# A change to a kernel

A Trainium2 kernel in raw Bass. Each change is traced through the code before it is run; then its result is given, and at the end why.

## The inputs

From the reference program:

~~~python
D_MODEL = 1024
BATCH = 1
SEQ = 512
DEPTH = 2
GRID_W = 64
CTX_LEN = 256
FOUR_GROUPS = 4
FOUR_GC = D_MODEL // 8
FOUR_WIDTH = FOUR_GROUPS * FOUR_GC
NA_HEADS = 8
NA_HEAD_DIM = D_MODEL // 16
NA_WIDTH = NA_HEADS * NA_HEAD_DIM
NA_WIN_ROWS = 8
NA_WIN_COLS = 16
POOL_SIZES = (2, 4, 8, 16)
POOL_GC = D_MODEL // len(POOL_SIZES)
MLP_HIDDEN = 4 * D_MODEL
N_MOD = 6
RMS_EPS = 1e-6
N_EVEN = (DEPTH + 1) // 2
N_ODD = DEPTH // 2
DEPTH_2 = 1
ATTN_HEAD_DIM = 64
ATTN_Q_HEADS = 16
ATTN_KV_HEADS = 2
ATTN_GROUP = ATTN_Q_HEADS // ATTN_KV_HEADS
ATTN_WIDTH = ATTN_Q_HEADS * ATTN_HEAD_DIM
ATTN_KV_WIDTH = ATTN_KV_HEADS * ATTN_HEAD_DIM
WINDOW = 128
ATTN_BLOCK = 128
HGRN_EXPAND = 128
HGRN_HEADS = D_MODEL // HGRN_EXPAND
HGRN_K = HGRN_EXPAND
HGRN_V = D_MODEL // HGRN_HEADS
HGRN_KEY_WIDTH = HGRN_HEADS * HGRN_K
HGRN_WIDTH = HGRN_HEADS * HGRN_V
CHUNK = 64
FFN_HIDDEN = -(-(8 * D_MODEL) // (3 * 256)) * 256
EPS = 1e-6
NEG_INF = -1e30
IN_WIDTH = sum(IN_SPLITS)
def setup_inputs(seed=0):
    out = dict(first_inputs(seed))
    for name, value in second_inputs(seed + 1).items():
        if name != "x":
            out[name + "_2"] = value
    return out
def setup_inputs(seed=0):
    import zlib
    import numpy as np
    out = dict(_drawn_inputs(seed))
    spreads = {}
    factors = {'norm1_g': 5.946,
     'q_norm_g': 8.0,
     'k_norm_g': 8.0,
     'rpb': 8.0,
     'norm_mix_g_2': 4.952,
     'b_in_2': 8.0,
     'attn_sinks_2': 58.927,
     'hgrn_lb_logits_2': 8.0,
     'hgrn_norm_g_2': 8.0,
     'norm_ffn_g_2': 3.247}
    for name, (base, spread) in spreads.items():
        noise = np.random.default_rng([zlib.crc32(name.encode()), seed]).standard_normal(out[name].shape)
        drawn = base * np.exp(spread * noise) if base else spread * noise
        out[name] = __import__('jax').numpy.asarray(drawn.astype(out[name].dtype))
    for name, factor in factors.items():
        out[name] = (out[name] * factor).astype(out[name].dtype)
    return out
~~~

## The kernel

This version passes the check below. Parts that the changes do not touch are left out, as marked.

~~~python
from contextlib import ExitStack
import numpy as np
import concourse.bass as bass
from concourse import mybir
F32 = mybir.dt.float32
F32R = mybir.dt.float32r
ALU = mybir.AluOpType
ACT = mybir.ActivationFunctionType
AX_X = mybir.AxisListType.X
P = 128
D = 1024
KC = D // P
S = 512
# ... lines 14 to 18 left out
KB = 1024
# ... lines 20 to 25 left out
FG = 4
RAW = 4
PLAN = [("v", 2), ("k", 2), ("q", 2), ("f", 2), ("wout", 4), ("mlp0", 32), ("pool", 4), ("mlp1", 32),
# ... lines 29 to 33 left out
BLOCKS = _at
NORM = {"x": 0, "ctx": 1, "mlp0": 2, "pool": 3, "mlp1": 4, "mix2": 5, "ffn": 6, "final": 7}
H_FROM = {"mlp0": FIRST["wout"], "pool": FIRST["mlp0"] + 28, "mix2": FIRST["mlp1"] + 28,
          "ffn": FIRST["wout2"], "final": FIRST["ffn"] + 30}
# ... lines 38 to 44 stand in the diff
HG_HEADS = 8
def build_program(nc, t):
    es = ExitStack()
    with es:
        def sem(name):
            return es.enter_context(nc.semaphore(name))
        base = 16512
        def at(name, shape, dt, offset):
            return nc.alloc_sbuf_tensor_at(name, shape, dt, offset=base + offset)
        o = 0
        h = at("h", [P, KC, S], F32, o); o += 16 * KB
        uh = at("uh", [P, KC, S], F32R, o); o += 16 * KB
        ul = at("ul", [P, KC, S], F32R, o); o += 16 * KB
# ... lines 58 to 63 left out
        A = o
        o += 92 * KB
        con = at("con", [P, C_END + 3], F32, o); o += 1568
        vec = at("vec", [P, V_END + 5], F32, o); o += 640
        bmod = at("bmod", [P, 96], F32, o); o += 384
        modc = at("modc", [P, 96], F32, o); o += 384
# ... lines 70 to 75 left out
        rc = at("rc", [P, 2, 4], F32, o); o += 32
# ... lines 77 to 85 left out
        fT = at("fT", [P, 4, S], F32, A + 24 * KB)
# ... lines 87 to 92 left out
        w4 = at("w4", [P, FG, P], F32, A + 61 * KB)
        uch = at("uch", [P, KC, L], F32R, A + 72 * KB)
        ucl = at("ucl", [P, KC, L], F32R, A + 64 * KB)
        dftc = at("dftc", [P, 2, S], F32, A + 64 * KB)
        dfts = at("dfts", [P, 2, S], F32, A + 68 * KB)
        ff = at("ff", [P, FG, 2, S // 2], F32, A + 72 * KB)
        sc = at("sc", [P, 3, 2, S], F32, A + 68 * KB)
        pT = at("pT", [P, 2, 2, S], F32, A + 80 * KB)
        sq = at("sq", [P, 2, S], F32, A + 80 * KB)
        tt = at("tt", [P, 2, S], F32, A + 84 * KB)
        ysb = at("ysb", [P, 2, 4, P], F32, A + 80 * KB)
        cw = at("cw", [P, FG, 2 * P], F32, A + 84 * KB)
        sqs0 = at("sqs0", [P, S], F32, A + 88 * KB)
# ... lines 106 to 111 stand in the diff
        ml = at("ml", [P, KC, S], F32R, A + 48 * KB)
        rsb = at("rsb", [P, S], F32, A + 78 * KB)
        ccol = at("ccol", [P, 2], F32, A + 77 * KB)
        r1 = at("r1", [P, 2, S], F32, A + 64 * KB)
        v1 = at("v1", [P, 2, S], F32, A + 68 * KB)
        band = at("band", [P, 3, FG, 144], F32, A)
        zt = at("zt", [P, FG, 4, BC], F32, A + 16 * KB)
# ... lines 119 to 154 left out
        bank = [nc.alloc_psum_tensor(f"bank{i}", [P, S], F32) for i in range(8)]
        raw_full = [sem(f"raw_full{i}") for i in range(RAW)]
        split_hi, split_lo = sem("split_hi"), sem("split_lo")
        bank_full = [sem(f"bank_full{i}") for i in range(4)]
        bank_free = [sem(f"bank_free{i}") for i in range(4)]
        c_in, const_in, x_in, ctx_in = sem("c_in"), sem("const_in"), [sem(f"x_in{i}") for i in range(2)], sem("ctx_in")
        modf_in = [sem(f"modf_in{i}") for i in range(8)]
        mraw_full = [sem(f"mraw_full{i}") for i in range(2)]
        macc, mcol_full, mcol_used = sem("macc"), sem("mcol_full"), sem("mcol_used")
        csil_ready, csilp_zero, csilp_ready, x_added, c_added, rows_full, rows_copied, mod0_full, mod0_ready, gx_ready = (
            sem("csil_ready"), sem("csilp_zero"), sem("csilp_ready"), sem("x_added"), sem("c_added"), sem("rows_full"), sem("rows_copied"),
            sem("mod0_full"), sem("mod0_ready"), sem("gx_ready"))
        sq_summed, sq_ready, sq_added, sum_full, root_ready, rstd_ready, rms_full = (
# ... lines 168 to 173 stand in the diff
        v_copied, vwin_in, tab_in, dft_in, w4_in = (
            sem("v_copied"), sem("vwin_in"), sem("tab_in"), sem("dft_in"), sem("w4_in"))
        hsq_ready, hsum_full, hroot_ready, hrstd_ready, hn_done = (
            sem("hsq_ready"), sem("hsum_full"), sem("hroot_ready"), sem("hrstd_ready"), sem("hn_done"))
        f_folded, cw_full, cw_ready, y_full, y_ready, four_full, four_hi, four_lo = (
            sem("f_folded"), sem("cw_full"), sem("cw_ready"), sem("y_full"), sem("y_ready"),
            sem("four_full"), sem("four_hi"), sem("four_lo"))
        tm_zero, tm_half, tm_ready, s_full, smax, p_exp, p_recip, p_norm = (
            sem("tm_zero"), sem("tm_half"), sem("tm_ready"), sem("s_full"), sem("smax"),
            sem("p_exp"), sem("p_recip"), sem("p_norm"))
        pt_full, pt_copied, o_full, o_hi, o_lo = sem("pt_full"), sem("pt_copied"), sem("o_full"), sem("o_hi"), sem("o_lo")
        square_ready, a_hi, a_lo = sem("square_ready"), sem("a_hi"), sem("a_lo")
        band_in, yp_full, yp_free = sem("band_in"), sem("yp_full"), sem("yp_free")
        b2_in, lb_ready, akv_ready = sem("b2_in"), sem("lb_ready"), sem("akv_ready")
        s2_full, smax2, sink_in, p2_exp, p2_recip, p2_norm = (
            sem("s2_full"), sem("smax2"), sem("sink_in"), sem("p2_exp"), sem("p2_recip"), sem("p2_norm"))
        pt2_full, pt2_copied, o2_full, o2_hi, o2_lo = sem("pt2_full"), sem("pt2_copied"), sem("o2_full"), sem("o2_hi"), sem("o2_lo")
        merged_ready, ga_open = sem("merged_ready"), sem("ga_open")
        GB_GATE = (gq0, sg, gq2, gq3)
        hg_in, att_zero = sem("hg_in"), sem("att_zero")
        q_sig, f_sig, k_done, f_lin, f_log = sem("q_sig"), sem("f_sig"), sem("k_done"), sem("f_lin"), sem("f_log")
        cum_ready, diff_ready, ex_done, qd_done, kd_done, qb_done, kr_done = (
            sem("cum_ready"), sem("diff_ready"), sem("ex_done"), sem("qd_done"), sem("kd_done"), sem("qb_done"), sem("kr_done"))
        krt_full, krt_copied, att_full, att_done, upd_full, st_done, oh_full = (
            sem("krt_full"), sem("krt_copied"), sem("att_full"), sem("att_done"), sem("upd_full"), sem("st_done"), sem("oh_full"))
        osq_ready, osum_full, oroot_ready, orstd_ready, on_ready, on_gated, yh_ready = (
            sem("osq_ready"), sem("osum_full"), sem("oroot_ready"), sem("orstd_ready"), sem("on_ready"), sem("on_gated"), sem("yh_ready"))
        y_hi, y_lo, m_hi, m_lo = sem("y_hi"), sem("y_lo"), sem("m_hi"), sem("m_lo")
        gs_ready, gz_ready, zv_ready, z_hi, z_lo, out_ready = (
            sem("gs_ready"), sem("gz_ready"), sem("zv_ready"), sem("z_hi"), sem("z_lo"), sem("out_ready"))
        out_done = sem("out_done")
# ... lines 205 to 209 left out
        ident = con[:, C_ID:C_ID + P]
        ones_h = con[:, C_ONH:C_ONH + P]
        ones_v = con[:, C_ONV:C_ONV + P]
        sel = con[:, C_SEL:C_SEL + 2]
        one_col = con[:, C_ONE:C_ONE + 1]
        eps_col = con[:, C_EPS:C_EPS + 1]
        epsq_col = con[:, C_EPSQ:C_EPSQ + 1]
        def f32(x):
            return x.bitcast(F32)
# ... lines 219 to 226 left out
        def chunks_of(b, per=0):
# ... lines 228 to 252 left out
        def added(name):
            return 6 * (NORM[name] - 2 - (NORM[name] > NORM["mlp1"]))
        def norm_sqs(name):
            return sqs0 if name == "ctx" else sqs1
        def norm_banks(name):
# ... lines 258 to 263 stand in the diff
            return bank[0] if MOD_EARLY <= 2 * p < MOD_MID else bank[7]
        def mod_part(m):
            if MOD_EARLY <= m < MOD_MID:
                return (mmid0, mmid1)[m % 2][:]
# ... lines 268 to 270 left out
        def plain_gain(name, k):
# ... lines 272 to 274 left out
            return vec[:, c:c + 1]
# ... lines 276 to 302 left out
        def _(sp):
# ... lines 304 to 308 left out
            def load_mod(m, q=0, per=0):
                if m < 2 and not per:
                    sp.wait_ge(mod0_full, 8)
                else:
                    mod_summed(sp, m - 2, q, per)
                if m == MOD_EARLY:
                    wait_block(sp, 7)
                sp.dma_start(mod_part(m), t["w_modr"][count(m, q, per)]).then_inc(mraw_full[m % 2], 16)
            sp.dma_start(craw[:], t["c_cols"]).then_inc(c_in, 16)
            sp.dma_start(con[:, 0:C_END], t["consts"]).then_inc(const_in, 16)
            sp.dma_start(vec[:, 0:V_END], t["vecs"]).then_inc(const_in, 16)
# ... lines 320 to 331 left out
            for b in range(8):
# ... lines 333 to 345 left out
                if b == 5:
                    sp.wait_ge(ctx_full, 4)
                    sp.dma_start(dftc[:], t["dftc"]).then_inc(dft_in, 16)
                    sp.dma_start(dfts[:], t["dfts"]).then_inc(dft_in, 16)
# ... lines 350 to 355 left out
            for m in range(MOD_EARLY, MOD_MID):
                load_mod(m)
            sp.wait_ge(y_full, FG)
# ... lines 359 to 362 left out
            for m in range(MOD_MID, MOD0):
                load_mod(m)
            m0 = FIRST["mlp0"]
            with sp.Fori(0, 4) as q:
                for j in range(8):
# ... lines 368 to 375 stand in the diff
                if g == 0:
                    wait_block(sp, FIRST["pool"] - 1)
                    sp.dma_start(band[:], t["band"]).then_inc(band_in, 16)
            b0 = FIRST["mlp1"]
# ... lines 380 to 414 left out
        def _(act):
            def split(b, q=0, per=0, part=None):
                s = b % RAW
                nk = chunks_of(b, per)
                if part == 1:
                    act.activation(wh[:, b % 2, nk // 2:nk], raw[:, s, nk // 2:nk], ACT.Copy).then_inc(split_hi, 1)
# ... lines 421 to 430 left out
                act.activation(wh[:, b % 2, 0:nk], raw[:, s, 0:nk], ACT.Copy).then_inc(split_hi, 1)
            def squares(name, src, ks, n=S):
                i = NORM[name]
                for k in ks:
# ... lines 435 to 439 left out
                    act.activation(sq[:, k % 2, 0:n], src[:, k, :], ACT.Square).then_inc(sq_ready, 1)
            def plain_highs(name, ks):
                for k in ks:
# ... lines 443 to 445 left out
                    act.activation(plain(name)[0][:, k, :], h[:, k, :], ACT.Identity, scale=plain_gain(name, k)).then_inc(xhi_ready, 1)
            def statistics(name, ks):
                for k in ks:
                    squares(name, h, (k,))
                    if name in EARLY:
                        plain_highs(name, (k,))
# ... lines 452 to 458 stand in the diff
                    if beside is not None and k in (2, 3):
                        split(beside, part=k - 2)
                    if between is not None and k == 6:
# ... lines 462 to 465 left out
                    if shift is None:
                        ins = act.activation(hi[:, k, :], tt[:, k % 2, 0:n], ACT.Copy)
                    else:
                        ins = act.activation(hi[:, k, :], tt[:, k % 2, 0:n], ACT.Identity, bias=shift(k))
# ... lines 470 to 473 left out
            for k in range(KC):
                h_wait(act, "x", k)
                act.activation(sqx[:, k, :], h[:, k, :], ACT.Square).then_inc(sq_ready, 1)
            split(0)
            root("x")
            def rows_out(u):
                act.wait_ge(rows_full, u + 1)
                act.activation(modrow[:, u % 2, :], bank[4 + u % 2][:, 0:2 * P], ACT.Copy).then_inc(rows_copied, 1)
            def squares_ctx(ks):
                for k in ks:
                    h_wait(act, "ctx", k)
                    act.activation(sqc[:, k, :], ctxT[:, k, :], ACT.Square).then_inc(sq_ready, 1)
            rows_out(0)
            for k in range(KC):
                act.wait_ge(t_ready, k + 1)
                act.activation(uh[:, k, :], tt[:, k % 2, :], ACT.Identity, bias=mx[:, k, 0, 0:1]).then_inc(uhi_ready, 1)
# ... lines 490 to 499 left out
            def hn_square(i):
# ... lines 501 to 503 left out
                act.activation(sq[:, i % 2], hn_place(i)[0], ACT.Square).then_inc(hsq_ready, 1)
            def hn_root(i):
# ... lines 506 to 508 left out
                if HN[i][0] == "q":
                    act.activation(tt[:, i % 2], bank[6][:], ACT.Sqrt, bias=epsq_col, scale=float(DH)).then_inc(hroot_ready, 1)
                else:
                    act.activation(tt[:, i % 2], bank[6][:], ACT.Sqrt, bias=eps_col).then_inc(hroot_ready, 1)
            for b in range(8):
                if b:
                    split(b + 1)
                if b in (1, 2):
                    act.wait_ge(ctx_full, b)
                    act.activation(vc[:, :, BC * (b - 1):BC * b], bank[3 + b][:].rearrange("p (a n) -> p a n", a=2), ACT.Copy).then_inc(ctx_free, 1)
# ... lines 519 to 521 left out
                for half in range(2):
# ... lines 523 to 529 left out
                    if b < 2:
                        act.wait_ge(bank_full[bi], used(b) + 1)
                        act.activation(vnat[:, 2 * half:2 * half + 2, BC * b:BC * b + BC],
                                       bank[bi][:].rearrange("p (a n) -> p a n", a=2), ACT.Copy).then_inc(bank_free[bi], 1)
                    if b >= 6:
                        act.wait_ge(bank_full[bi], used(b) + 1)
# ... lines 536 to 548 stand in the diff
                    act.wait_ge(smax, 2 * i + e + 1)
                    act.activation(x, x, ACT.Exp, scale=-1.0, bias=stat[:, 3 + 10 * (i % 2), e:e + 1],
                                   accum_out=stat[:, 7 + 10 * (i % 2), e:e + 1]).then_inc(p_exp, 1)
            def copy_pt(i):
                if i >= 2:
                    act.wait_ge(o_full, i - 1)
                for e in range(2):
                    act.wait_ge(pt_full, 2 * i + e + 1)
                    act.activation(pT[:, i % 2, e, :], bank[6 + e][:], ACT.Copy).then_inc(pt_copied, 1)
            def o_high(hp):
                act.wait_ge(o_full, 4 * hp + 4)
                if hp == 0:
                    mod_summed(act, MOD_MID - 1)
                act.activation(uh[:, 4 + hp, :].rearrange("p (r w c) -> p w r c", r=ROWS, c=QC),
                               bank[2 + hp % 2][:].rearrange("p (w r c) -> p w r c", r=ROWS, c=QC), ACT.Copy).then_inc(o_hi, 1)
# ... lines 564 to 579 left out
            def mlp(layer, after):
                b0 = FIRST[f"mlp{layer}"]
                def group(q, last=False, first=False):
                    for j in range(8):
                        for half in range(2 if j < 4 else 0):
                            bi, m = bank_of(b0 + j, half), 2 * j + half
                            if first and j == 0:
# ... lines 587 to 589 left out
                                act.activation(r1[:, m % 2], tt[:, half], ACT.Relu, bias=ccol[:, half:half + 1]).then_inc(first_done, 1)
# ... lines 591 to 614 left out
            def pool_out(g):
                for half in range(2):
                    bi = bank_of(b0 + g, half)
                    act.wait_ge(bank_full[bi], used(b0 + g) + 1)
                    act.activation(zt[:, g, 2 * half:2 * half + 2, :], bank[bi][:].rearrange("p (a n) -> p a n", a=2), ACT.Copy).then_inc(bank_free[bi], 1)
# ... lines 620 to 623 left out
            for k in range(KC):
                h_wait(act, "mlp1", k)
                act.wait_ge(sum_full, NORM["mlp1"]) if k < 2 else act.wait_ge(sq_summed, k - 1)
                act.activation(sq[:, k % 2], h[:, k, :], ACT.Square).then_inc(sq_ready, 1)
# ... lines 628 to 634 left out
            for j in range(5):
                for half in range(2 if j < 4 else 1):
                    bi = bank_of(b0 + j, half)
                    out, col = (aqT[:, 2 * j + half, :], V_BQ + 2 * j + half) if j < 4 else (akT[:], V_BK)
                    if j == 0:
                        act.wait_ge(bank_free[bi], used(b0) + 1)
                        act.activation(out, tt[:, half], ACT.Identity, bias=vec[:, col:col + 1]).then_inc(first_done, 1)
                        continue
                    act.wait_ge(bank_full[bi], used(b0 + j) + 1)
                    act.activation(out, bank[bi][:], ACT.Identity, bias=vec[:, col:col + 1]).then_inc(bank_free[bi], 1)
# ... lines 645 to 811 left out
        def _(pool):
# ... lines 813 to 838 left out
            def fold(g):
                b = 6 + g // 2
                pool.wait_ge(bank_free[bank_of(b, g % 2)], used(b) + 1)
                up, down = fT[:, g, 1:256], fT[:, g, 511:256:-1]
                pool.tensor_copy(ff[:, g, 0, 0:1], fT[:, g, 0:1])
                pool.tensor_tensor(ff[:, g, 0, 1:256], up, down, ALU.add)
                pool.tensor_tensor(ff[:, g, 1, 1:256], up, down, ALU.subtract).then_inc(f_folded, 1)
# ... lines 846 to 858 left out
            for i, (hp, w) in enumerate(PAIRS):
# ... lines 860 to 863 left out
                for e in range(2):
                    if i >= 2:
                        pool.wait_ge(smax, 2 * (i - 2) + e + 1)
                    pool.tensor_tensor(tm[:, i % 2, e, 0:256].rearrange("p (j c) -> p j c", c=WIN),
                                       tab[:, ROWS * (2 * hp + e):ROWS * (2 * hp + e) + ROWS, TOFF[w]:TOFF[w] + WIN],
                                       mask[:, TMASK[w], :].rearrange("p (j c) -> p j c", c=WIN), ALU.add).then_inc(tm_ready, 1)
# ... lines 870 to 909 left out
        def _(pe):
# ... lines 911 to 914 left out
            def product(b, xh, xl, q=0, per=0, nk=KC, ready=None, after=None):
                pe.wait_ge(split_lo, count(b, q, per) + 1)
                order = [(k, half) for k in range(nk) for half in range(2)] if ready else [(k, half) for half in range(2) for k in range(nk)]
                for k, half in order:
                    bi = bank_of(b, half)
                    if k == 0 and (per or b >= 2):
                        pe.wait_ge(bank_free[bi], used(b, q, per))
                    if ready and not half:
                        ready(k)
                    w = slice(P * half, P * half + P)
                    last = passes(bank[bi][:], wh[:, b % 2, k, w], wl[:, b % 2, k, w], xh[:, k, :], xl[:, k, :], k == 0, k == nk - 1)
                    if k == nk - 1:
                        last.then_inc(bank_full[bi], 1)
                        if after:
                            after(half)
            def normed(name):
                return lambda k: pe.wait_ge(ulo_ready, 8 * NORM[name] + k + 1)
            def product_by_token(b, first=0, nk=KC, ready=None):
                pe.wait_ge(split_lo, b + 1)
                for half in range(2):
# ... lines 935 to 937 left out
                    for a in range(2):
                        tok = slice(P * (2 * half + a), P * (2 * half + a) + P)
                        for k in range(nk):
                            if ready and half == 0 and a == 0:
                                ready(first + k)
                            last = passes(bank[bi][:, BC * a:BC * a + BC], uh[:, first + k, tok], ul[:, first + k, tok], wh[:, b % 2, k, :], wl[:, b % 2, k, :], k == 0, k == nk - 1)
                    last.then_inc(bank_full[bi], 1)
# ... lines 945 to 959 stand in the diff
                        pe.matmul(sums_[:, a:a + 1], norm_sqs(name)[:, P * a:P * a + P], ones_v[:, 0:1], start=(a == 0), stop=False, skip_group_check=True)
                    pe.wait_ge(sq_ready, 8 * i + 8)
                    for a in range(n // P):
                        last = pe.matmul(sums_[:, a:a + 1], sq[:, 1, P * a:P * a + P], ones_v[:, 0:1], start=False, stop=(a == n // P - 1), skip_group_check=True)
                last.then_inc(sum_full, 1)
            def norm_spread(name, n=S):
# ... lines 966 to 972 stand in the diff
                if name not in ("x", "ctx"):
                    keep_clock(2)
                norm_spread(name, n)
                if name not in ("x", "ctx"):
                    keep_clock(8)
            def first_product(name, b):
                def ready(k):
# ... lines 980 to 984 left out
                product(b, *plain(name), ready=ready)
            def mod_columns(p, q=0, per=0):
                if per or p:
                    pe.wait_ge(mcol_used, p + per // 2 * q if per else p)
                mod_summed(pe, 2 * p + 1, q, per)
                for a in range(4):
                    last = pe.matmul(mod_bank(p)[:, a:a + 1], acc[:, p % 2, P * a:P * a + P], one_col, start=True, stop=True)
                last.then_inc(mcol_full, 1)
# ... lines 993 to 1031 left out
            def head_sum(i):
# ... lines 1033 to 1035 left out
                pe.matmul(bank[6][:], ones_h, sq[:, i % 2], start=True, stop=True).then_inc(hsum_full, 1)
# ... lines 1037 to 1067 left out
            def beside(b):
                def after(half):
# ... lines 1070 to 1099 left out
            def fourier_y(g):
                if g == 0:
# ... lines 1102 to 1105 left out
                    pe.wait_ge(mcol_used, MOD_EARLY // 2)
# ... lines 1107 to 1110 left out
                for part in range(2):
                    for a in range(2):
                        o = 2 * P * part + P * a
                        last = pe.matmul(y[:, o:o + P], ff[:, g, part, P * a:P * a + P], cw[:, g, P * part:P * part + P], start=True, stop=True)
                        if part and not a:
                            pe.matmul(y[0:1, o:o + P], fT[:, g, 256:257], cw[:, g, 0:P], start=True, stop=True)
                last.then_inc(y_full, 1)
            def fourier_out(g):
# ... lines 1119 to 1128 stand in the diff
                if g < FG - 1:
                    fourier_y(g + 1)
# ... lines 1131 to 1137 stand in the diff
                if i == 0:
                    pe.wait_ge(four_lo, 4)
                    for n in range(len(HN)):
                        hn_wait_done(pe, n)
                elif i == 1:
                    pe.wait_ge(mcol_used, MOD_MID // 2)
# ... lines 1144 to 1154 left out
            def turn(i):
                if i == 0:
                    pe.wait_ge(y_ready, FG)
# ... lines 1158 to 1164 left out
            def values(i):
# ... lines 1166 to 1168 left out
                if w == 0 and hp >= 2:
                    pe.wait_ge(o_lo, hp - 1)
# ... lines 1171 to 1188 left out
                    for k in range(KC):
                        last = pe.matmul(bank[4][:, half:half + 1], raw[:, b % RAW, k, P * half:P * half + P], mod(0, 3, k), start=(k == 0), stop=(k == KC - 1))
                last.then_inc(ccol_full, 1)
# ... lines 1192 to 1200 stand in the diff
                    for j in range(8):
                        if first and j == 0:
                            first_product("mlp0", b0)
                        elif j < 4:
                            product(b0 + j, uh, ul, q, 8, ready=normed(f"mlp{layer}") if j == (1 if first else 0) else None)
                        else:
                            product(b0 + j, ah, al, q, 8,
                                    ready=(lambda k: pe.wait_ge(a_lo, SQ0 + 32 * layer + k + 1 + 8 * q)) if j == 4 else None)
                        if layer == 0 and j in ((2, 4, 6) if first else (1, 3, 5)):
                            mod_columns(MOD0 // 2 + (j - 1) // 2, q, 6)
# ... lines 1211 to 1220 left out
            for m in range(KC):
# ... lines 1222 to 1229 left out
                for i in range(4):
                    lo, hi = max(0, P * i - 8), min(S, P * i + P + 8)
                    kind = 0 if i == 0 else 2 if i == 3 else 1
                    r = lo - (P * i - 8)
# ... lines 1234 to 1239 stand in the diff
            first_product("mix2", b0)
            for j in range(1, 4):
                product(b0 + j, uh, ul, ready=normed("mix2") if j == 1 else None)
            def half_and_half(b, first_by_token, q=0, per=0):
# ... lines 1244 to 1313 left out
            for j in range(4, 8):
                product(FIRST["ga"] + j, ah, al, ready=(lambda k: pe.wait_ge(o2_lo, k + 1)) if j == 4 else None)
# ... lines 1316 to 1352 left out
            def out_sum(n):
                pe.wait_ge(osq_ready, n + 1)
                pe.matmul(bank[4][:], ones_v, osq[:], start=True, stop=True).then_inc(osum_full, 1)
# ... lines 1356 to 1383 left out
            for j in range(2, 8):
                if j < 4:
                    product(FIRST["gb"] + j, uh, ul)
                else:
                    product(FIRST["gb"] + j, ah, al, ready=(lambda k: pe.wait_ge(y_lo, k + 1)) if j == 4 else None)
            for j in range(4):
                product(FIRST["wout2"] + j, uh, ul, ready=(lambda k: pe.wait_ge(m_lo, k + 1)) if j == 0 else None)
            b0 = FIRST["ffn"]
            first_product("ffn", b0)
            for q in range(2):
                for j in range(1 - q, 12):
                    if j < 8:
                        product(b0 + 12 * q + j, uh, ul, ready=normed("ffn") if not q and j == 1 else None)
                    else:
                        product(b0 + 12 * q + j, ah, al, ready=(lambda k: pe.wait_ge(z_lo, k + 1 + 8 * q)) if j == 8 else None)
            for j in range(10):
                if j < 6:
                    product(b0 + 24 + j, uh, ul)
                else:
                    product(b0 + 24 + j, ah, al, nk=6, ready=(lambda k: pe.wait_ge(z_lo, 16 + k + 1)) if j == 6 else None)
            normalise("final")
        @block.vector
        def _(dve):
            def norm_factor(name, n=S):
                i, c = NORM[name], n // P
# ... lines 1409 to 1415 stand in the diff
                dve.tensor_tensor(mx[:, u], bank[4 + u % 2][:, 2 * P:2 * P + 4].rearrange("p (e a) -> p e a", a=2), b.to_broadcast([P, 2, 2]), ALU.add).then_inc(mod0_ready, 1)
                dve.wait_ge(mod0_ready, u + 1)
                out = gm[:, 0:2, :].rearrange("p a k -> p (a k)")[:, 2 * u:2 * u + 2]
                dve.scalar_tensor_tensor(out, mx[:, u, 1], 1.0, vec[:, V_G1 + u:V_G1 + u + 1].to_broadcast([P, 2]), ALU.add, ALU.mult).then_inc(gx_ready, 1)
                dve.wait_ge(gx_ready, u + 1)
            def norm(name, src, gain, shift, hi, lo, n=S):
                i, rms = NORM[name], norm_banks(name)[1]
                dve.wait_ge(rms_full, i + 1)
                def scaled(k):
                    if k >= 2:
                        dve.wait_ge(ulo_ready, 8 * i + k - 1)
                    dve.scalar_tensor_tensor(tt[:, k % 2, 0:n], src[:, k, :], gain(k), rms[:, 0:n], ALU.mult, ALU.mult).then_inc(t_ready, 1)
# ... lines 1428 to 1441 left out
                for k in range(KC + 1):
                    if k < KC:
                        scaled(k)
                    if k == 0 and name in EARLY:
                        dve.tensor_copy(rsb[:], rms[:]).then_inc(rsb_ready, 1)
                    if k:
                        low(k - 1)
            def plain_lows(name, ks):
                hi, lo = plain(name)
                for k in ks:
                    dve.wait_ge(xhi_ready, 8 * EARLY[name] + k + 1)
                    dve.scalar_tensor_tensor(lo[:, k, :], h[:, k, :], plain_gain(name, k), f32(hi[:, k, :]), ALU.mult, ALU.subtract).then_inc(xlo_ready, 1)
            def first_scale(name, b):
                for half in range(2):
                    bi = bank_of(b, half)
                    dve.wait_ge(bank_full[bi], used(b) + 1)
                    if half == 0:
                        dve.wait_ge(rsb_ready, EARLY[name] + 1)
                        dve.wait_ge(ulo_ready, 8 * NORM[name] + 8)
                    dve.tensor_tensor(tt[:, half], bank[bi][:], rsb[:], ALU.mult).then_inc(bank_free[bi], 1)
            def gain_of(n, scale, g):
                dve.scalar_tensor_tensor(gm[:, n, :], scale, 1.0, g, ALU.add, ALU.mult).then_inc(gain_ready, 1)
                dve.wait_ge(gain_ready, n - 1)
            def mod_sum(m, q=0, per=0):
                n, p = (4 * m + 4 * per * q, m // 2 + per // 2 * q) if per else (4 * m, m // 2)
                a, part, k0 = acc[:, m // 2 % 2], mod_part(m), 4 * (m % 2)
                dve.wait_ge(mraw_full[m % 2], 16 * (m // 2 + 1) + 8 * per * q if per else 16 * (m // 2 + 1))
                if m % 2 == 0:
                    if per and m == MOD0:
                        dve.wait_ge(mcol_full, p)
                    elif m >= 4:
                        dve.wait_ge(mcol_full, p - 1)
                    dve.tensor_scalar(a, part[:, 0], csil[:, 0, 0:1], None, ALU.mult).then_inc(macc, 1)
                for k in range(1 - m % 2, 4):
                    dve.wait_ge(macc, n + k)
                    dve.scalar_tensor_tensor(a, part[:, k], csil[:, k0 + k, 0:1], a, ALU.mult, ALU.add).then_inc(macc, 1)
            def mod_store(p, q=0, per=0):
                dve.wait_ge(mcol_full, p + 1 + per // 2 * q if per else p + 1)
                c = 16 + 4 * p
                if per:
                    c = c + 2 * per * q
                    out, b = modc[:, bass.ds(c, 4)], bmod[:, bass.ds(c, 4)]
                else:
                    out, b = modc[:, c:c + 4], bmod[:, c:c + 4]
                dve.tensor_tensor(out, mod_bank(p)[:, 0:4], b, ALU.add).then_inc(mcol_used, 1)
# ... lines 1487 to 1491 left out
            for k in range(1, KC):
                dve.wait_ge(sq_ready, k + 1)
                if k > 1:
                    dve.wait_ge(x_added, k - 1)
                dve.tensor_tensor(sqx[:, k, :], sqx[:, k - 1, :], sqx[:, k, :], ALU.add).then_inc(x_added, 1)
# ... lines 1497 to 1501 left out
            def hn_scale(i):
                src, free, out = hn_place(i)
                dve.wait_ge(hroot_ready, i + 1)
                dve.reciprocal(tt[:, i % 2], tt[:, i % 2]).then_inc(hrstd_ready, 1)
                dve.wait_ge(hrstd_ready, i + 1)
                if HN[i][0] != "q":
                    dve.scalar_tensor_tensor(out, src, vec[:, V_KG:V_KG + 1], tt[:, i % 2], ALU.mult, ALU.mult).then_inc(free, 1)
# ... lines 1509 to 1513 left out
            for p in range(3):
                mod_sum(2 * p)
                mod_sum(2 * p + 1)
                if p:
                    mod_store(p - 1)
            for b in range(3, 8):
                for half in (-1, 0, 1):
                    if (b, half) in HN_AFTER:
                        hn_scale(HN_AFTER[b, half])
                    if (b, half) == (3, 0):
                        mod_store(2)
# ... lines 1525 to 1540 stand in the diff
                    dve.wait_ge(pt_full, 2 * (i - 2))
                else:
                    dve.wait_ge(four_full, 4)
                for e in range(2):
                    dve.wait_ge(tm_ready, 2 * i + e + 1)
                    dve.tensor_tensor_reduce(sc[:, i % 3, e, :], bank[S_BANKS[i % 2][e]][:], tm[:, i % 2, e, :], -1.0, 3e38, ALU.add, ALU.min,
                                             stat[:, 3 + 10 * (i % 2), e:e + 1]).then_inc(smax, 1)
            def normalise(i):
                dve.wait_ge(p_exp, 2 * i + 2)
                dve.reciprocal(stat[:, 9 + 10 * (i % 2), :], stat[:, 7 + 10 * (i % 2), :]).then_inc(p_recip, 1)
# ... lines 1551 to 1554 left out
            def o_low(hp):
# ... lines 1556 to 1560 left out
                last.then_inc(o_lo, 1)
# ... lines 1562 to 1569 left out
            def add_to_h(b, m, gate, q=0, per=0):
                bi = bank_of(b, m % 2)
                dve.wait_ge(bank_full[bi], used(b, q, per) + 1)
                if gate is None:
                    ins = dve.tensor_tensor(h[:, m, :], bank[bi][:], h[:, m, :], ALU.add)
                else:
                    ins = dve.scalar_tensor_tensor(h[:, m, :], bank[bi][:], gate, h[:, m, :], ALU.mult, ALU.add)
# ... lines 1577 to 1583 stand in the diff
                    dve.tensor_copy(ccol[:], bank[4][:, 0:2]).then_inc(ccol_ready, 1)
                for half in range(2):
                    add_to_h(b, 2 * (b - 8) + half, mod(0, 2, 2 * (b - 8) + half), 0)
# ... lines 1587 to 1596 stand in the diff
                b0, n0 = FIRST[f"mlp{layer}"], 32 * layer
                def group(q, last=False, first=False):
                    for j in range(8):
                        if first and j == 0:
                            first_scale("mlp0", b0)
                        if layer == 0 and j < 6:
                            mod_sum(MOD0 + j, q, 6)
                        for half in range(2):
# ... lines 1605 to 1619 left out
                            dve.tensor_tensor(al[:, m], v1[:, m % 2], f32(ah[:, m]), ALU.subtract).then_inc(a_lo, 1)
# ... lines 1621 to 1638 left out
            dve.tensor_tensor(gm[:, 5, :], modc[:, 64:72], vec[:, V_PS:V_PS + 8], ALU.mult).then_inc(gain_ready, 1)
# ... lines 1640 to 1642 left out
            for m in range(KC):
                dve.wait_ge(yp_full, m + 1)
                dve.scalar_tensor_tensor(h[:, m, :], bank[4 + m % 2][:], gm[:, 5, m:m + 1], h[:, m, :], ALU.mult, ALU.add).then_inc(yp_free, 1)
# ... lines 1646 to 1648 left out
            dve.tensor_tensor(lbs[:, 0, :], vec[:, V_LB:V_LB + 8], vec[:, V_LB + 8:V_LB + 16], ALU.subtract).then_inc(lb_ready, 1)
            dve.tensor_scalar(lbs[:, 2, :], vec[:, V_BHF:V_BHF + 8], -1.0, None, ALU.mult).then_inc(lb_ready, 0 + 1)
# ... lines 1651 to 1653 left out
            dve.tensor_scalar(lbs[:, 1, :], lbs[:, 0, :], -1.0, 1.0, ALU.mult, ALU.add).then_inc(lb_ready, 1)
# ... lines 1655 to 1658 left out
            dve.tensor_tensor(av[:], bank[bank_of(b, 1)][:].rearrange("p (a n) -> p a n", a=4),
                              bvrow[:].rearrange("p (a n) -> p a n", a=1).to_broadcast([P, 4, P]), ALU.add).then_inc(bank_free[bank_of(b, 1)], 1)
            sinks = vec[:, V_SINK:V_SINK + 16].rearrange("p (e c) -> p c e", e=2)
            def row_max2(i):
# ... lines 1663 to 1670 left out
                for e in range(2):
                    dve.tensor_tensor_reduce(sc2[:, i % 2, e, 0:w], bank[S2_BANKS[i % 2][e]][:, 0:w], wmask[:, min(n, 1), 0:w], -DH ** -0.5,
                                             sc2[:, i % 2, e, w:w + 1], ALU.add, ALU.min, stat[:, 3 + 10 * (i % 2), e:e + 1]).then_inc(smax2, 1)
            def total2(i):
                dve.wait_ge(p2_exp, 2 * i + 2)
                dve.reciprocal(stat[:, 9 + 10 * (i % 2), :], stat[:, 7 + 10 * (i % 2), :]).then_inc(p2_recip, 1)
# ... lines 1677 to 1680 left out
            def o2_low(c):
                dve.wait_ge(o2_hi, c + 1)
                dve.tensor_tensor(al[:, c, :], bank[c % 2][:], f32(ah[:, c, :]), ALU.subtract).then_inc(o2_lo, 1)
            def gate_out(g):
                b, half = FIRST["ga"] + g // 2, g % 2
                dve.wait_ge(bank_full[bank_of(b, half)], used(b) + 1)
                dve.tensor_scalar(merged[:, g, :], bank[7][:], vec[:, V_BGA + g:V_BGA + g + 1], None, ALU.add).then_inc(bank_free[bank_of(b, half)], 1)
# ... lines 1688 to 1823 left out
            for k in range(KC):
                dve.wait_ge(y_hi, k + 1)
                dve.tensor_tensor(al[:, k, :], yh[:, k, :], f32(ah[:, k, :]), ALU.subtract).then_inc(y_lo, 1)
# ... lines 1827 to 1837 left out
            def hidden(j, n, m0):
# ... lines 1839 to 1847 left out
                for half in range(2):
# ... lines 1849 to 1854 left out
                    dve.tensor_tensor(al[:, m], gz[:, half], f32(ah[:, m]), ALU.subtract).then_inc(z_lo, 1)
# ... lines 1856 to 1870 left out
            dve.wait_ge(rms_full, NORM["final"] + 1)
            for k in range(KC):
                dve.scalar_tensor_tensor(fin[:, k, :], h[:, k, :], vec[:, V_FIN + k:V_FIN + k + 1], norm_banks("final")[1][:], ALU.mult, ALU.mult).then_inc(out_ready, 1)
# ... lines 1874 to 1879 left out
def layout(i):
# ... lines 1881 to 1899 left out
    t["vecs"] = np.concatenate([by_feature(x) for x in (
        i["norm1_g"], i["norm2_g"], np.tile(i["q_norm_g"][0], 2), np.tile(i["k_norm_g"][0], 2), i["norm_mix_g_2"], i["norm_ffn_g_2"],
# ... lines 1902 to 1913 left out
    down = np.zeros((3 * D, D), f)
# ... lines 1915 to 1921 left out
    con = np.zeros((P, C_END), f)
    con[:, C_ID:C_ID + P] = np.eye(P)
# ... lines 1924 to 1928 left out
    for e in range(2):
        con[e::32, C_SEL + e] = 1
    t["consts"] = con
    n = np.arange(S)
    ang = 2 * np.pi * (np.outer(n, n) % S) / S
    up, down = np.cos(ang[:S // 2]), -np.sin(ang[:S // 2])
    down[0] = np.cos(ang[S // 2])
    t["dftc"] = up.astype(f).reshape(2, P, S).transpose(1, 0, 2)
    t["dfts"] = down.astype(f).reshape(2, P, S).transpose(1, 0, 2)
    n = np.arange(P)
    ang = 2 * np.pi * (np.outer(n, n) % P) / P
    t["cs"] = (np.concatenate([np.cos(ang), np.sin(ang)], axis=1) / 256).astype(f)
    m = np.full((3, QC, WIN), NEG, f)
# ... lines 1942 to 1946 left out
    t["mask"] = np.ascontiguousarray(np.broadcast_to(m.transpose(1, 0, 2)[None, :, :, None, :], (ROWS, QC, 3, ROWS, WIN))).reshape(P, 3, 256)
    full = np.zeros((4, S, S))
# ... lines 1949 to 1976 left out
~~~

## The check

Each version is built for the chip and then run in the instruction-level simulator with its race detector on. The run must end, and the outputs must be finite and agree with the reference within bounds. A version can fail by a data race, a semaphore race, a deadlock, NaN or inf, wrong values, a read of memory that it has not written, or a refusal by the build. The simulator fills memory that was never written with NaN and refuses most reads of bytes that still belong to an earlier tile.

## Change 1, to the kernel above

~~~diff
--- before.py
+++ after.py
@@ -38,7 +38,7 @@
 EARLY = {"mlp0": 0, "mix2": 1, "ffn": 2}
 THIRD = {"mlp0": FIRST["mlp0"] + 2, "mix2": FIRST["aq"] + 2, "ffn": FIRST["ffn"] + 2}
 MOD0 = 16
-MOD_EARLY, MOD_MID = 6, 12
+MOD_EARLY, MOD_MID = 6, 10
 C_ID, C_ONH, C_ONE, C_EPS, C_EPSQ, C_ONV, C_SEL, C_END = 0, 128, 256, 257, 258, 259, 387, 389
 V_G1, V_G2, V_QG, V_KG, V_MIX, V_FFN, V_FIN, V_PS, V_HG, V_BQ, V_BK, V_BGA, V_BGB, V_BHQ, V_BHF, V_BHG, V_LB, V_SINK, V_END = (
     0, 16, 32, 33, 34, 42, 50, 58, 66, 74, 82, 83, 91, 99, 107, 115, 123, 139, 155)
@@ -106,6 +106,7 @@
         sqs1 = at("sqs1", [P, S], F32, A + 72 * KB)
         mask = at("mask", [P, 3, 256], F32, A + 24 * KB)
         acc = at("acc", [P, 2, 2 * BC], F32, A + 88 * KB)
+        rrow = at("rrow", [P, 2, P], F32, A + 88 * KB)
         ah = at("ah", [P, KC, S], F32R, A)
         al = at("al", [P, KC, S], F32R, A + 16 * KB)
         mh = at("mh", [P, KC, S], F32R, A + 32 * KB)
@@ -168,6 +169,7 @@
             sem("sq_summed"), sem("sq_ready"), sem("sq_added"), sem("sum_full"), sem("root_ready"), sem("rstd_ready"), sem("rms_full"))
         t_ready, uhi_ready, ulo_ready = sem("t_ready"), sem("uhi_ready"), sem("ulo_ready")
         gain_ready = sem("gain_ready")
+        sin_copied, uf_ready = sem("sin_copied"), sem("uf_ready")
         xhi_ready, xlo_ready, rsb_ready, first_done = sem("xhi_ready"), sem("xlo_ready"), sem("rsb_ready"), sem("first_done")
         ccol_full, ccol_ready = sem("ccol_full"), sem("ccol_ready")
         ctx_full, ctx_free = sem("ctx_full"), sem("ctx_free")
@@ -258,6 +260,10 @@
             return bank[6], bank[7]
         def gain_x(k, e):
             return gm[:, 0:2, :].rearrange("p a k -> p (a k)")[:, 2 * k + e:2 * k + e + 1]
+        def sin_part(g):
+            return fT[:].rearrange("p g n -> p (g n)")[:, 768 + 256 * g:768 + 256 * g + 256]
+        def out_sum_of(g):
+            return ff[:, g].rearrange("p a n -> p (a n)")
         def mod_summed(eng, m, q=0, per=0):
             eng.wait_ge(macc, 4 * (m + 1) + 4 * per * q if per else 4 * (m + 1))
         def mod_bank(p):
@@ -368,8 +374,8 @@
                     if j == 4:
                         sp.wait_ge(ccol_full, 1)
                     load(m0 + j, (t["w1_0"] if j < 4 else t["w2_0"])[4 * q + j % 4], q, 8)
-                    if j < 6:
-                        load_mod(MOD0 + j, q, 6)
+                    if j >= 2:
+                        load_mod(MOD0 + j - 2, q, 6)
             b0 = FIRST["pool"]
             for g in range(FG):
                 load(b0 + g, t["w_pool"][g], nk=2)
@@ -452,7 +458,8 @@
             def root(name, n=S):
                 i = NORM[name]
                 act.wait_ge(sum_full, i + 1)
-                act.activation(rc[:, 0, 0:n // P], norm_banks(name)[0][:, 0:n // P], ACT.Sqrt, bias=eps_col, scale=P / D).then_inc(root_ready, 1)
+                out, c = (rrow[:, 0, :], P) if name == "mlp1" else (rc[:, 0, 0:n // P], n // P)
+                act.activation(out, norm_banks(name)[0][:, 0:c], ACT.Sqrt, bias=eps_col, scale=P / D).then_inc(root_ready, 1)
             def highs(name, shift, hi, n=S, beside=None, between=None):
                 i = NORM[name]
                 for k in range(KC):
@@ -536,13 +543,20 @@
                         if b == 6 and half == 0:
                             act.wait_ge(vwin_in, 16 * 32)
                         act.activation(fT[:, 2 * (b - 6) + half, :], bank[bi][:], ACT.Copy).then_inc(bank_free[bi], 1)
-            for g in range(FG):
+            def y_copy(g):
                 act.wait_ge(y_full, g + 1)
                 if g >= 2:
                     act.wait_ge(four_full, g - 1)
                 act.activation(ysb[:, g % 2], bank[6 + g % 2][:].rearrange("p (a n) -> p a n", a=4), ACT.Copy).then_inc(y_ready, 1)
+            y_copy(0)
+            y_copy(1)
+            for g in range(FG):
                 act.wait_ge(four_full, g + 1)
-                act.activation(uh[:, g, :], bank[4 + g % 2][:], ACT.Copy).then_inc(four_hi, 1)
+                act.activation(sin_part(g)[:, 1:256], bank[4 + g % 2][:, 257:512], ACT.Copy).then_inc(sin_copied, 1)
+                if g < FG - 2:
+                    y_copy(g + 2)
+                act.wait_ge(uf_ready, g + 1)
+                act.activation(uh[:, g, :], out_sum_of(g), ACT.Copy).then_inc(four_hi, 1)
             def exp(i):
                 for e in range(2):
                     x = sc[:, i % 3, e, :]
@@ -945,15 +959,18 @@
             def keep_clock(n):
                 for _ in range(n):
                     pe.matmul(bank[5][:, 0:P], ident, ident, start=True, stop=True)
+            def row_sum(k):
+                pe.wait_ge(sq_ready, 8 * NORM["mlp1"] + k + 1)
+                for a in range(S // P):
+                    last = pe.matmul(norm_banks("mlp1")[0][32 * a:32 * a + 32, 0:P], ones_v[:, 0:32], sq[:, k % 2, P * a:P * a + P], start=(k == 0), stop=(k == KC - 1), skip_group_check=True)
+                if k < KC - 1:
+                    last.then_inc(sq_summed, 1)
+                return last
             def norm_sum(name, n=S):
                 i, sums_ = NORM[name], norm_banks(name)[0]
                 if name == "mlp1":
-                    for k in range(KC):
-                        pe.wait_ge(sq_ready, 8 * i + k + 1)
-                        for a in range(n // P):
-                            last = pe.matmul(sums_[:, a:a + 1], sq[:, k % 2, P * a:P * a + P], ones_v[:, 0:1], start=(k == 0 and a == 0), stop=(k == KC - 1 and a == n // P - 1), skip_group_check=True)
-                        if k < KC - 1:
-                            last.then_inc(sq_summed, 1)
+                    row_sum(KC - 2)
+                    last = row_sum(KC - 1)
                 else:
                     pe.wait_ge(sq_added, added(name) + 6)
                     for a in range(n // P):
@@ -966,7 +983,10 @@
                 i, rms = NORM[name], norm_banks(name)[1]
                 pe.wait_ge(rstd_ready, i + 1)
                 for a in range(n // P):
-                    last = pe.matmul(rms[:, P * a:P * a + P], rc[:, 1, a:a + 1].to_broadcast([P, P]), ident, start=True, stop=True)
+                    if name == "mlp1":
+                        last = pe.matmul(rms[:, P * a:P * a + P], one_col[32 * a:32 * a + 1].to_broadcast([1, P]), rrow[32 * a:32 * a + 1, 1, :], start=True, stop=True)
+                    else:
+                        last = pe.matmul(rms[:, P * a:P * a + P], rc[:, 1, a:a + 1].to_broadcast([P, P]), ident, start=True, stop=True)
                 last.then_inc(rms_full, 1)
             def normalise(name, n=S):
                 norm_sum(name, n)
@@ -1119,10 +1139,12 @@
                 if g == 0:
                     pe.wait_ge(dft_in, 32)
                 if g >= 2:
-                    pe.wait_ge(four_lo, g - 1)
+                    pe.wait_ge(uf_ready, g - 1)
                 pe.wait_ge(y_ready, g + 1)
-                for a in range(4):
-                    last = pe.matmul(bank[4 + g % 2][:], ysb[:, g % 2, a, :], (dftc if a < 2 else dfts)[:, a % 2, :], start=(a == 0), stop=(a == 3))
+                for a in range(2):
+                    pe.matmul(bank[4 + g % 2][:, 0:257], ysb[:, g % 2, a, :], dftc[:, a, 0:257], start=(a == 0), stop=(a == 1))
+                for a in range(2):
+                    last = pe.matmul(bank[4 + g % 2][:, 257:512], ysb[:, g % 2, 2 + a, :], dfts[:, a, 1:256], start=(a == 0), stop=(a == 1))
                 last.then_inc(four_full, 1)
             fourier_y(0)
             for g in range(FG):
@@ -1131,7 +1153,7 @@
                 fourier_out(g)
                 if g == 0:
                     pe.wait_ge(bank_free[bank_of(6, 0)], used(6) + 1)
-                else:
+                elif g < 3:
                     mod_columns(MOD_EARLY // 2 + g - 1)
             def scores(i):
                 hp, w = PAIRS[i]
@@ -1192,9 +1214,10 @@
             for b in range(8, 12):
                 if b == 11:
                     shift_columns(FIRST["mlp0"])
-                product(b, uh, ul, ready=(lambda k: pe.wait_ge(o_lo, max(k - 3, 1))) if b == 8 else None)
+                product(b, uh, ul, ready=(lambda k: pe.wait_ge(o_lo, max(k - 3, 1))) if b == 8 else None,
+                        after=(lambda half: mod_columns(5) if half == 0 else None) if b == 9 else None)
                 if b % 2:
-                    mod_columns(MOD_MID // 2 + (b - 8) // 2)
+                    mod_columns(6 + (b - 8) // 2)
             def mlp(layer):
                 b0, i = FIRST[f"mlp{layer}"], NORM[f"mlp{layer}"]
                 def group(q, first=False):
@@ -1234,6 +1257,8 @@
                     last = pe.matmul(bank[4 + m % 2][:, lo:hi], zt[:, g, i, w], band[:, kind, g, r:r + hi - lo],
                                      start=(i == 0), stop=(i == 3), skip_group_check=True)
                 last.then_inc(yp_full, 1)
+                if m >= 2:
+                    row_sum(m - 2)
             normalise("mlp1")
             mlp(1)
             b0 = FIRST["aq"]
@@ -1409,7 +1434,10 @@
                 dve.wait_ge(root_ready, i + 1)
                 if i:
                     dve.wait_ge(rms_full, i)
-                dve.reciprocal(rc[:, 1, 0:c], rc[:, 0, 0:c]).then_inc(rstd_ready, 1)
+                if name == "mlp1":
+                    dve.reciprocal(rrow[:, 1, :], rrow[:, 0, :]).then_inc(rstd_ready, 1)
+                else:
+                    dve.reciprocal(rc[:, 1, 0:c], rc[:, 0, 0:c]).then_inc(rstd_ready, 1)
             def columns_ready(u):
                 dve.wait_ge(mod0_full, u + 1)
                 b = bmod[:, u:u + 9:8].rearrange("p (e a) -> p e a", a=1)
@@ -1525,16 +1553,24 @@
             for a in range(2):
                 dve.wait_ge(cw_full, a + 1)
                 dve.tensor_copy(cw[:, 2 * a:2 * a + 2, :].rearrange("p a n -> p (a n)"), bank[4 + a][:]).then_inc(cw_ready, 1)
+            def unfold(g):
+                dve.wait_ge(sin_copied, g + 1)
+                c, sn, out = bank[4 + g % 2], sin_part(g), out_sum_of(g)
+                dve.tensor_tensor(out[:, 1:256], c[:, 1:256], sn[:, 1:256], ALU.add)
+                dve.tensor_tensor(out[:, 257:512], c[:, 255:0:-1], sn[:, 255:0:-1], ALU.subtract)
+                dve.tensor_copy(out[:, 0:512:256], c[:, 0:512:256]).then_inc(uf_ready, 1)
+            def four_low(g):
+                dve.wait_ge(four_hi, g + 1)
+                dve.tensor_tensor(ul[:, g, :], out_sum_of(g), f32(uh[:, g, :]), ALU.subtract).then_inc(four_lo, 1)
             mod_sum(MOD_EARLY)
             mod_sum(MOD_EARLY + 1)
             for g in range(FG):
-                dve.wait_ge(four_hi, g + 1)
-                dve.tensor_tensor(ul[:, g, :], bank[4 + g % 2][:], f32(uh[:, g, :]), ALU.subtract).then_inc(four_lo, 1)
+                unfold(g)
                 if g < 2:
-                    mod_sum(MOD_EARLY + 2 * g + 2)
-                    mod_sum(MOD_EARLY + 2 * g + 3)
-                if g < 3:
-                    mod_store(MOD_EARLY // 2 + g)
+                    mod_sum(MOD_EARLY + 2 + g)
+                four_low(g)
+                if g in (1, 2):
+                    mod_store(MOD_EARLY // 2 + g - 1)
             def row_max(i):
                 dve.wait_ge(s_full, i + 1)
                 if i >= 3:
@@ -1577,7 +1613,6 @@
                 ins.then_inc(bank_free[bi], 1)
             mod_sum(MOD_MID)
             mod_sum(MOD_MID + 1)
-            gain_of(2, modc[:, 32:40], vec[:, V_G2:V_G2 + 8])
             for b in range(8, 12):
                 if b == 11:
                     dve.wait_ge(ccol_full, 1)
@@ -1587,10 +1622,15 @@
                     if b > 8:
                         plain_lows("mlp0", (2 * (b - 9) + half,))
                 if b == 8:
-                    mod_sum(MOD_MID + 2)
-                    mod_sum(MOD_MID + 3)
+                    mod_sum(12)
+                    mod_store(5)
+                    dve.wait_ge(mcol_used, 6)
+                    gain_of(2, modc[:, 32:40], vec[:, V_G2:V_G2 + 8])
+                    mod_sum(13)
                 if b % 2:
-                    mod_store(MOD_MID // 2 + (b - 8) // 2)
+                    mod_store(6 + (b - 8) // 2)
+                if b in (9, 10):
+                    mod_sum(b + 5)
             plain_lows("mlp0", (6, 7))
             dve.wait_ge(mcol_used, MOD0 // 2)
             def mlp(layer):
~~~

### Trace

**Step 1, the hunks.**
- `MOD_MID` goes from 12 to 10, so m=10,11 leave `mmid0/1` and p=5 moves from `bank[0]` to `bank[7]`.
- New `rrow`, 1 KiB at A+88 KB, beside `acc` and `sqs0`. New semaphores `sin_copied`, `uf_ready`.
- New views `sin_part(g)` (in `fT`) and `out_sum_of(g)` (all of `ff[:, g]`).
- SP issues mlp0 mod loads from j=2 on.
- `root` writes `rrow` for mlp1.
- ACT: `y_copy`, a copy of bank columns 257:512, then `uh` from `ff`.
- PE: `row_sum` (four column tiles) and a K=1 spread for mlp1. The Fourier product is cut into cosine columns 0:257 and sine columns 1:256.
- PE mod columns: p=3,4 in Fourier, p=5 inside b=9, p=6,7 after b=9 and b=11.
- PE `row_sum(m-2)` inside the pool loop.
- DVE: reciprocal on `rrow`, `unfold`, `four_low`, mod sums and stores re-timed, `gain_of(2)` moved into b=8.

**Step 2, `sin_part` bytes.** Flat indices 768+256g: g=0 writes 769..1023, which is `fT[:,1,257:512]`; g=1 writes 1025..1279; g=2 writes 1281..1535; g=3 writes 1537..1791. `mask` holds 3·256·4 = 3072 bytes at the same base, so it ends exactly at flat 768. The Nyquist elements `fT[:,g,256]` are at 768, 1280 and 1792 for g=1..3, and none is written. Can a fold still be reading? `sin_copied` g+1 follows `four_full` g+1. PE issues `fourier_y(g + 1)` before `fourier_out(g)`, and that product consumes fold g+1. For g=0 the write touches `fT[:,1]`, already folded. Other buffers that share these bytes may be in left-out lines.

**Step 3, `ff` reuse and the ACT/DVE handshake.** `unfold(0)` writes `ff[:,0]` after `sin_copied` 1, hence after `y_full` 1, so the stationary reads of `ff[:,0]` are over. ACT reads it after `uf_ready` 1, and DVE subtracts after `four_hi` 1. PE overwrites bank 4 at g=2 after `uf_ready` 1, and at g=3 overwrites bank 5 after `uf_ready` 2. ACT's own bank read came before `sin_copied`. `row_max(1)` puts `sc[:,1]` on 72..76 KB, over `ff[:,0:2]`, but DVE has by then passed `four_hi` 4. Ordered.

**Step 4, PSUM flags in `fourier_out`.** The cosine group (a=0,1) is closed before the sine group's `start=(a == 0)`. That start clears bits, not data, as the Trainium skill's PSUM page says, so columns 0:257 survive. ACT copies 255 columns into 255 slots. Shapes agree.

**Step 5, does the unfold compute the same transform?** The before code formed all 512 columns as dftc·y(0,1) + dfts·y(2,3). The after code uses out[n] = C[n]+S[n] and out[512−n] = C[n]−S[n], with out[0]=C[0] and out[256]=C[256]. This needs every row of `dfts` to be odd in n. `layout`, unchanged, has `down = -np.sin(...)` and then `down[0] = np.cos(ang[S // 2])`. Row 0 is therefore cos(πn) = (−1)^n, which is even.

**Step 6, is row 0 fed by something nonzero?** In `fourier_y`, part=1, a=0 runs `pe.matmul(y[0:1, o:o + P], fT[:, g, 256:257], cw[:, g, 0:P], start=True, stop=True)`. Partition 0 of block 2 of `ysb` is therefore the unpaired position 256, multiplied by cosine weights; call it E. The fold pairs 1..255 with 511..257, so E reaches the output only through this row. After the change S[n] = odd part + (−1)^n·E.
- n=1: out[1] is right; out[511] has +E where −E is due, an error of 2|E|.
- n=128: out[384] has −E instead of +E.
- n=255: out[257] is again off by 2|E|.
- n=0 and 256: `out[:, 0:512:256]` is copied from `c[:, 0:512:256]`, the cosine part only; column 0 of `dfts` is no longer used, so E is missing.

Does another hunk add E to the cosine part? `dftc` holds rows 0..255 only, and no diff line touches the contents of `dfts`, `fourier_y` or `layout`. Nothing restores it. E is one of 512 positions: 2/√512 is about 9% of a typical value on half the tokens, finite, and it enters `uh`/`ul` chunks 0..3 for `wout`.

**Step 7, mod schedule.** `mod_sum(8)` waits `mcol_full` 3, `mod_columns(3)` comes after `fourier_out(1)`, and `mod_columns(4)` waits `mcol_used` 4 from `mod_store(3)`. `scores(1)` waits 5, met by stores 3 and 4. DVE at b=8 waits in `mod_store(5)` for `mcol_full` 6, which PE gives after half 0 of b=9; the mod sums needed for that, 10 and 11, are already done. No cycle in the printed lines.

**Step 8, moved `gain_of(2)`.** It formerly preceded `add_to_h` of b=8, and now follows it. If ACT's `plain_highs("mlp0")` reads `gm[:,2]` under only an `h_wait`, chunks 0 and 1 would be unordered. The waits and the gain's source are left out (443 to 445, 272 to 274), so this stays open.

**Step 9, mlp0 loads.** At j=0 DVE needs `load_mod(16)`, issued after block j=2 loads; that raw slot needs only older splits. At j=5, `load_mod(21)` follows block 7, whose slot needs split 3, independent of this sum. It runs.

**Step 10, mlp1 statistics.** `row_sum` k=0..5 in m=2..7, then 6 and 7: eight in all. Each a writes partitions 32a..32a+31, and its start clears only that quadrant. The spread has K=1 operands at partitions 0, 32, 64 and 96, four different row tiles writing `rms`, one bank, with no wait between. The PSUM page says writes from different row tiles to one bank × quadrant can collide. Whether the simulator models this is not shown, so it is a second risk, and the matmul values themselves are right.

**Step 11, weighing.** The even row in the sine half gives finite wrong Fourier outputs on every schedule. The gain order and the row-tile writes are possible races resting on unseen lines or checker behaviour. The forecast is a value mismatch, with a race report as the lesser possibility.

Verdict before the run: it gives wrong values (chance of passing: 6 in 100).

### Result

The version failed with a data race.

~~~text
PsumBankConflict: PSUM bank conflict (core 0): PE WRITE(bank7) and the earlier PE WRITE(bank7) both use PSUM bank 7, partitions 0-31, and nothing orders them: the earlier instruction is PE instruction #3189 and engine PE is only synchronized with PE instructions through #3186. PSUM collision: two Tensor Engine matmuls from different row tiles (stationary operands at SBUF partitions 0 and 32, tiling mode 32x128) write the same PSUM bank quadrant (partitions 0-127 and 0-127) without ordering. The PE array runs different row tiles of one tiling mode concurrently; on trn2 this is NRT error 1004 (PSUM_COLLISION) at 4 or more fp32 columns per matmul and silently wrong sums at 1-2 columns.
Prior Instruction I-6426 :  PE Matmult wait:S[rstd_ready]>=5 out=[dt.float32@bank7_set:[[512, 128], [1, 128]]] in=[dt.float32@rrow_101_set+128:[[256, 1], [1, 128]], dt.float32@con_58_set+256:[[392, 1], [0, 128]]] start_tensor_calc=True stop_tensor_calc=True tile_size=(32, 128) tile_position=(0, 0) 
Current Instruction I-6427 :  PE Matmult out=[dt.float32@bank7_set+128:[[512, 128], [1, 128]]] in=[dt.float32@rrow_101_set+8320:[[256, 1], [1, 128]], dt.float32@con_58_set+12800:[[392, 1], [0, 128]]] start_tensor_calc=True stop_tensor_calc=True tile_size=(32, 128) tile_position=(32, 0) 
~~~

## Trying a fix

Step 10 named this: I-6426 and I-6427, row tiles (0, 0) and (32, 0), write bank7 unordered. Stationaries spanning 128 partitions give one row tile; row_sum already fills every rrow row. Steps 5 and 6 found a value fault waiting behind it, also mended.

~~~diff
--- before.py
+++ after.py
@@ -985,5 +985,5 @@
                 for a in range(n // P):
                     if name == "mlp1":
-                        last = pe.matmul(rms[:, P * a:P * a + P], one_col[32 * a:32 * a + 1].to_broadcast([1, P]), rrow[32 * a:32 * a + 1, 1, :], start=True, stop=True)
+                        last = pe.matmul(rms[:, P * a:P * a + P], ident[:, 32 * a:32 * a + 1].to_broadcast([P, P]), rrow[:, 1, :], start=True, stop=True)
                     else:
                         last = pe.matmul(rms[:, P * a:P * a + P], rc[:, 1, a:a + 1].to_broadcast([P, P]), ident, start=True, stop=True)
@@ -1142,6 +1142,7 @@
                     pe.wait_ge(uf_ready, g - 1)
                 pe.wait_ge(y_ready, g + 1)
-                for a in range(2):
-                    pe.matmul(bank[4 + g % 2][:, 0:257], ysb[:, g % 2, a, :], dftc[:, a, 0:257], start=(a == 0), stop=(a == 1))
+                for a in range(3):
+                    wave = dftc[:, a, 0:257] if a < 2 else dfts[:].rearrange("p a n -> p (a n)")[:, 256:513]
+                    pe.matmul(bank[4 + g % 2][:, 0:257], ysb[:, g % 2, a, :], wave, start=(a == 0), stop=(a == 2))
                 for a in range(2):
                     last = pe.matmul(bank[4 + g % 2][:, 257:512], ysb[:, g % 2, 2 + a, :], dfts[:, a, 1:256], start=(a == 0), stop=(a == 1))
@@ -1973,5 +1974,7 @@
     ang = 2 * np.pi * (np.outer(n, n) % S) / S
     up, down = np.cos(ang[:S // 2]), -np.sin(ang[:S // 2])
-    down[0] = np.cos(ang[S // 2])
+    down[:P, S // 2:] = 0
+    down[0, S // 2:] = np.cos(ang[S // 2, :S // 2])
+    down[P, 0] = 1
     t["dftc"] = up.astype(f).reshape(2, P, S).transpose(1, 0, 2)
     t["dfts"] = down.astype(f).reshape(2, P, S).transpose(1, 0, 2)
~~~

Each identity column picks row 32a exactly, and all four writes share one row tile. The unused half of dfts now carries the 257 alternating weights into the cosine columns, while row 0 of the sine columns is zero, so the unfold is right. The third Fourier product needs no new semaphore. The risks are the flat 256:513 view and unseen lines after mlp1's spread, which the stopped run never reached. Chance of passing: 84 in 100.

The patched version passed the check.

The run confirms that the two mends together pass; it does not test either alone, and the patched version was not run on a chip. The patch cures the fault and adds no wait; it gives up the K=1 form of the spread. The forecast's "unused half of dfts now carries the 257 alternating weights" counts one too many: that half holds 256 of them, and the last is `dfts[0, 1, 0]`, set by `down[P, 0] = 1`.

## Why change 1 failed

The deciding rule is in the Trainium skill's PSUM page: matmuls from different row tiles of one tiling mode may not write one bank and quadrant unsynchronised, even at disjoint columns. Before the change the spread's operands spanned all 128 partitions, so queue order was enough.

The second fault follows from the code. An unfold by C+S and C−S is right only if every row of the sine half is odd in n and every row of the cosine half is even. The full 512-column product needed no such symmetry, so row 0 of `dfts` did no harm before.

A chip would be harmed by the spread: the page gives error 1004 at four or more fp32 columns, and here there are 128. Not run on a chip.

The trace in hindsight. Step 10 had the place and the rule, then weakened it to "can collide" and set it aside with "Whether the simulator models this is not shown". The page reports the collision as measured, and the check counts it as a data race.

Step 11 went wrong in calling it only a possible race. The four matmuls stand in one loop with no semaphore between them, so the lack of order holds on every schedule. The race detector stops the run at that pair, while wrong values are judged on finished outputs. Being certain did not make the value fault come first.

The even row of `dfts` in steps 5 and 6 follows from the printed code as a real second fault, but no run shows it alone: the first stopped before the values were compared, and the patched version mends both. Step 8's open question about `gain_of` drew no report in either run.

To carry over. When a change gives matmuls operands over fewer than 128 partitions, so that they can fall in different row tiles, check that no two different row tiles of one tiling mode write the same PSUM bank and quadrant unordered; disjoint columns and PE program order do not protect them. Rank such a race ahead of a value fault, which is only seen once the run ends.
